# A change to a kernel

A Trainium2 kernel in raw Bass. Each change is traced through the code before it is run; then its result is given, and at the end why.

## The inputs

From the reference program:

~~~python
D_MODEL = 1024
BATCH = 1
SEQ = 256
DEPTH = 1
RET_HEADS = 4
RET_DK = 256
RET_DV = 512
RET_CHUNK = 128
RET_QK_W = RET_HEADS * RET_DK
RET_V_W = RET_HEADS * RET_DV
ATT_GROUPS = ((128, 1), (512, 4), (2048, 16))
N_ATT_GROUPS = len(ATT_GROUPS)
ATT_HEADS_PER_GROUP = 4
ATT_HEAD_DIM = 128
ATT_GROUP_W = ATT_HEADS_PER_GROUP * ATT_HEAD_DIM
N_ATT_HEADS = N_ATT_GROUPS * ATT_HEADS_PER_GROUP
REL_BUCKETS = 32
REL_MAX_DIST = 2048
D_FF = 4 * D_MODEL
N_BRANCHES = 2
RMS_EPS = 1e-6
GN_EPS = 1e-5
ROPE_BASE = 10000.0
IN_SIZES = ([RET_QK_W, RET_QK_W, RET_V_W, RET_V_W]
            + [ATT_GROUP_W] * (3 * N_ATT_GROUPS)
            + [D_MODEL] * N_BRANCHES)
IN_COLS = sum(IN_SIZES)
IN_OFFSETS = [sum(IN_SIZES[:i + 1]) for i in range(len(IN_SIZES) - 1)]
DEPTH_2 = 2
MLA_HEADS = 8
MLA_NOPE = 64
MLA_ROPE = 32
MLA_V = 64
MLA_Q_RANK = 256
MLA_KV_RANK = 128
Q_BLOCK = 128
POS_MAX_OFFSET = 4096
MLSTM_HEADS = 4
MLSTM_DH = 64
MLSTM_CHUNK = 64
M_INIT = -1e30
TOP_K = 2
def setup_inputs(seed=0):
    out = dict(first_inputs(seed))
    for name, value in second_inputs(seed + 1).items():
        if name != "x":
            out[name + "_2"] = value
    return out
def setup_inputs(seed=0):
    import zlib
    import numpy as np
    out = dict(_drawn_inputs(seed))
    spreads = {}
    factors = {'norm1_g': 3.435,
     'ret_gn_g': 5.767,
     'ret_gn_b': 5.675,
     'norm2_g': 2.747,
     'mla_q_norm_2': 8.0,
     'mla_kv_norm_2': 8.0,
     'mlstm_norm_2': 8.0,
     'ssd_conv_b_2': 8.0,
     'ssd_d_2': 8.0,
     'ssd_norm_2': 6.902,
     'router_group_b_2': 8.0,
     'router_expert_b_2': 7.161}
    for name, (base, spread) in spreads.items():
        noise = np.random.default_rng([zlib.crc32(name.encode()), seed]).standard_normal(out[name].shape)
        drawn = base * np.exp(spread * noise) if base else spread * noise
        out[name] = __import__('jax').numpy.asarray(drawn.astype(out[name].dtype))
    for name, factor in factors.items():
        out[name] = (out[name] * factor).astype(out[name].dtype)
    return out
~~~

## The kernel

This version passes the check below. Parts that the changes do not touch are left out, as marked.

~~~python
from contextlib import ExitStack
import concourse.bass as bass
import numpy as np
from concourse import mybir
F32 = mybir.dt.float32
F32R = mybir.dt.float32r
I32 = mybir.dt.int32
ALU = mybir.AluOpType
ACT = mybir.ActivationFunctionType
AX = mybir.AxisListType
P = 128
S = 256
TOK = S // P
D = 1024
KC = D // P
NT = 512
# ... lines 17 to 19 left out
N_AH = len(GROUPS) * AH
BUCKETS, MAX_DIST = 32, 2048
FF_TILES = 4096 // NT
LAYERS = 2
MH, NOPE, ROPE, MV = 8, 64, 32, 64
QD = NOPE + ROPE
# ... lines 26 to 32 left out
ALPHA = (2 * LAYERS) ** 0.25
# ... lines 34 to 58 left out
L_UQ = L_UKV + 1
L_REST = L_UQ + 2
N_POS2 = 3 * UP
L_OUT = L_REST + N_POS2
# ... lines 63 to 65 left out
UNITS = U_LAYERS + LAYERS * L_UNITS
# ... lines 67 to 89 left out
ACC_ATT = 2
ACC_WO = 3
ACC_MLP = 4
ACC_LAYERS = 4
LACC = 2
G_CREDIT = 2
ROW2 = {}
_at = 0
for _n, _w in (("ln1_g", D), ("ln1_b", D), ("ln2_g", D), ("ln2_b", D), ("q_norm", 256), ("kv_norm", 128),
               ("gate_bias", 24), ("a_log", 8), ("d_skip", 4), ("ssd_norm", 256), ("mlstm_norm", 256),
               ("router_b", 20)):
# ... lines 101 to 106 stand in the diff
N_POS = U_ATT_OUT - POS0
PER_GROUP = 3 * UP
def head_at(p, after):
    q = p - after
    g, h = q // PER_GROUP, q % PER_GROUP // 2
    return g * AH + h if q >= 0 and q % 2 == 0 and g < len(GROUPS) and h < AH else None
def turn_at(p):
    g, n = (p + UP) // PER_GROUP, (p + UP) % PER_GROUP
    return (g, n) if n < 4 and g < len(GROUPS) else None
def ring_round(r):
    return r + sum(b <= r for b in ADA_BEFORE)
def ada_round(i):
    return i + ADA_BEFORE[i]
def program(nc, A):
    ctx = ExitStack()
    with ctx:
# ... lines 123 to 126 left out
        def sem(name):
            return ctx.enter_context(nc.semaphore(name))
# ... lines 129 to 136 left out
        x_sb = sb("x_sb", [P, TOK, D])
        mod = sb("mod", [P, 6 * D])
        ident = sb("ident", [P, P])
        arena = sb("arena", [P, 20480])
        scr = sb("scr", [P, 2, 384])
# ... lines 142 to 144 left out
        AC = pb("AC", [P, 4, NT])
        T = pb("T", [P, 2, NT])
        AC_tok = AC[:, :, :].rearrange("p (t c) n -> p t (c n)", t=TOK)
# ... lines 148 to 164 left out
        unit_used = sem("unit_used")
# ... lines 166 to 191 left out
        as_out = sem("as_out")
        aeT_ready = sem("aeT_ready")
        ae_ready = sem("ae_ready")
        ao_ready = sem("ao_ready")
        ao_out = sem("ao_out")
        lse_diff = sem("lse_diff")
        lse_exp = sem("lse_exp")
        gate_read = sem("gate_read")
        norm2_loaded = sem("norm2_loaded")
        cst2_loaded = sem("cst2_loaded")
        normf_loaded = sem("normf_loaded")
# ... lines 203 to 208 stand in the diff
        sp_exp = sem("sp_exp")
        kv_out = sem("kv_out")
        mqkT_ready = sem("mqkT_ready")
        mqkT_out = sem("mqkT_out")
        sx_T = sem("sx_T")
        sx_out = sem("sx_out")
        rows_T = sem("rows_T")
        rows_out = sem("rows_out")
        mmax_ready = sem("mmax_ready")
        meT_ready = sem("meT_ready")
        me_ready = sem("me_ready")
# ... lines 220 to 256 left out
        q_ready = sem("q_ready")
# ... lines 258 to 262 left out
        q_out = sem("q_out")
# ... lines 264 to 271 left out
        kv_ready = sem("kv_ready")
# ... lines 273 to 291 left out
        rel = [W[:, 0:1536], mod[:, 0:1536], arena[:, 18432:19968]]
        rel = [r.rearrange("p (h n) -> p h n", h=AH) for r in rel]
        a_e = arena[:, 9 * 1024:9 * 1024 + 768].rearrange("p (b n) -> p b n", b=2)
        a_eT = [W[:, 1536:1920], mod[:, 1536:1920]]
        amx, anm, aden = sm[:, 64:88], sm[:, 88:112], sm[:, 112:136]
        aM, adiff, afac, aD = sm[:, 136:144], sm[:, 144:168], sm[:, 168:192], sm[:, 192:200]
        P2 = arena[:, 0:5120].rearrange("p (t n) -> p t n", t=TOK)
        HB = arena[:, 5120:7168].rearrange("p (t n) -> p t n", t=TOK)
        WK = 7168
# ... lines 301 to 304 left out
        row2 = {n: mod[:, a:b] for n, (a, b) in ROW2.items()}
        V2 = mod[:, ROWS2 + 8:ROWS2 + 8 + 1024].rearrange("p (t n) -> p t n", t=TOK)
        cvw = sm[:, 400:436]
        cv_w, cv_b = cvw[:, 0:30].rearrange("p (c k) -> p c k", k=CONV), cvw[:, 30:36]
        inv_row = sm[:, 436:452]
        cosM = sm[:, 368:400].rearrange("p (t n) -> p t n", t=TOK)
        sinM = sm[:, 860:892].rearrange("p (t n) -> p t n", t=TOK)
        about_zero, about_mean, norm_eps = [sm[:, a:a + 1] for a in (20, 21, 22)]
        Q = arena[:, WK:WK + 1536].rearrange("p (t n) -> p t n", t=TOK)
        KF = arena[:, WK + 1536:WK + 3072].rearrange("p (t n) -> p t n", t=TOK)
# ... lines 315 to 329 left out
        cbs = [scr[:, :, :].rearrange("p b n -> p (b n)")[:, 0:512], arena[:, WK + 1560:WK + 2072]]
# ... lines 331 to 363 left out
        def done(n):
            return n + SLOTS
        @block.sync
        def _(sp):
            def piece(at, s):
                src = A["w_stream"][at] if isinstance(at, int) else A["w_stream"][bass.ds(at, 1), :, :].rearrange("o p n -> p (o n)")
                sp.dma_start(w_raw[:, s * PIECE:(s + 1) * PIECE, :].rearrange("p u n -> p (u n)"), src).then_inc(raw_landed[s], 16)
            n_ring = RAW // PIECE
            sp.dma_start(ccol, A["c_col"]).then_inc(c_loaded, 16)
            for s in range(n_ring):
                piece(s, s)
                if s == 0:
                    sp.wait_ge(mod_cleared_a, 1)
                    sp.dma_start(mod[0:1, 0:2 * D], A["b_ada"][:, 0:2 * D]).then_inc(ada_b_loaded, 16)
            rounds = sorted([(ada_round(i), "ada", i) for i in range(N_ADA)]
                            + [(ring_round(r), "unit", r) for r in range(ADA_BEFORE[-1] + 1)])
            for (_, kind, k), (at, _, _) in zip(rounds, rounds[1:]):
                for s in range(n_ring):
# ... lines 382 to 384 left out
                    if at == 1 and s == 1:
                        sp.dma_start(x_sb[:, :, :], A["x"].rearrange("b (t p) d -> p (b t) d", p=P)).then_inc(x_loaded, 16)
                        sp.dma_start(W[:, 0:D], A["norm1_g"].partition_broadcast(P)).then_inc(norm1_loaded, 16)
                if at == 1:
                    sp.dma_start(ident[:, :], A["identity"]).then_inc(ident_loaded, 16)
                if at == 2:
                    sp.dma_start(arena[:, 18432:20480], A["const1"]).then_inc(cst_loaded, 16)
                    sp.dma_start(inv_row, A["inv_freq"].partition_broadcast(P)).then_inc(pos_loaded, 16)
                    sp.dma_start(pos_i[:, :], A["pos_col"]).then_inc(pos_loaded, 16)
# ... lines 394 to 397 left out
            for t in range(TOK):
                sp.wait_ge(x_ready, LAYERS * TOK + t + 1)
                sp.dma_start(A["out"][0, t * P:(t + 1) * P, :], x_sb[:, t, :]).then_inc(out_stored, 16)
            sp.wait_ge(out_stored, 16 * TOK)
        @block.gpsimd
        def _(pool):
            pool.memset(mod[:, 2 * D:], 0.0).then_inc(mod_cleared_b, 1)
# ... lines 405 to 414 left out
            with pool.Fori(0, LAYERS) as l:
# ... lines 416 to 429 left out
        def _(act):
            def hi(n, k):
# ... lines 432 to 436 left out
                act.wait_ge(unit_used, n + k + 1)
# ... lines 438 to 441 left out
            def turn_hi(n, dst, c0, nch, free=None):
                for t in range(TOK):
                    act.wait_ge(t_ready, n + t + 1)
                    if free is not None and t == 0:
                        act.wait_ge(unit_used, free)
                    act.activation(dst[:, c0:c0 + nch, t * P:(t + 1) * P],
                                   T[:, t, 0:nch * P].rearrange("p (c n) -> p c n", n=P), ACT.Copy).then_inc(t_hi, 1)
            def down_his(n, k, t, pairs, after=None):
                for q in range(pairs + 1):
                    if q < pairs:
                        turn_hi(t + 2 * q, yT_hi, 2 * (q % 2), 2, done(n + (k + 2 * q - 2)) if q >= 2 else None)
# ... lines 453 to 464 left out
            def activate(kind, n_done):
                act.wait_ge(unit_used, n_done)
# ... lines 467 to 470 left out
            def ffn_step(kind, e, last, n, k, t, ndown):
# ... lines 472 to 475 left out
                for j in range(ahead):
                    if j == UP:
                        activate(kind, done(n + k))
                    hi(n, k + j)
                if ahead <= UP:
                    activate(kind, done(n + k))
            def mod_rows(i):
                act.wait_ge(mod_sum, i + 1)
                v = ADA_ORDER[i]
                act.activation(mod[:, v * D:(v + 1) * D].rearrange("p (b n) -> p b n", b=2), G[:, :, :], ACT.Copy).then_inc(mod_out, 1)
            act.dma_start(onehot, A["onehot"]).then_inc(bias_in_loaded, 16)
            act.dma_start(tab[0:BUCKETS, :], A["rel_bias"]).then_inc(bias_in_loaded, 16)
            act.wait_ge(mod_cleared_b, 1)
            act.dma_start(mod[0:1, 2 * D:], A["b_ada"][:, 2 * D:]).then_inc(ada_b2_loaded, 16)
# ... lines 490 to 506 left out
            act.dma_start(A["rel_scratch"][:, 0:P, :].rearrange("h p n -> p h n"), bias_vec).then_inc(bias_stored, 16)
# ... lines 508 to 510 left out
            act.dma_start(mod[:, 0:2048], A["gn_g"].partition_broadcast(P)).then_inc(gn_g_loaded, 16)
            act.dma_start(W, A["gn_b"].partition_broadcast(P)).then_inc(gn_b_loaded, 16)
            for j in range(N_RET_IN + 1):
# ... lines 514 to 524 left out
                if 8 <= j < N_RET_IN:
                    act.wait_ge(unit_used, done(U_RET_IN + UP * (j + 1)))
# ... lines 527 to 533 left out
            def load_bias(q):
# ... lines 535 to 537 left out
                flat = A["rel_scratch"].rearrange("h p n -> h (p n)")[g * AH:(g + 1) * AH, :]
# ... lines 539 to 545 left out
            for p in range(-UP, N_POS):
# ... lines 547 to 556 left out
                if k is not None:
# ... lines 558 to 560 left out
                    act.activation(a_e[:, k % 2, 0:P], scr[:, k % 2, 0:P], ACT.Exp, bias=anm[:, 2 * k:2 * k + 1],
                                   accum_out=aden[:, 2 * k:2 * k + 1])
                    act.activation(a_e[:, k % 2, P:384], scr[:, k % 2, P:384], ACT.Exp, bias=anm[:, 2 * k + 1:2 * k + 2],
# ... lines 564 to 574 left out
                if j >= 0 and p % UP == UP - 1:
                    act.wait_ge(unit_used, done(U_GATE + UP * (j + 1)))
                    act.activation(tile((1, 2, 4, 5)[j]), (G, AC)[j % 2][:, 0:2, :], ACT.Sigmoid).then_inc(gate_read, 1)
            his(U_ATT_OUT - 1 + SLOTS, U_ATT_OUT + SLOTS)
            act.wait_ge(ao_ready, N_AH)
            act.dma_start(norm2_row, A["norm2_g"].partition_broadcast(P)).then_inc(norm2_loaded, 16)
            down_his(0, U_ATT_OUT, T_ATT, 2)
            down_his(0, U_WO, T_MERGE, 4)
            act.dma_start(arena[:, 17024:18432], A["const2"]).then_inc(cst2_loaded, 16)
            act.dma_start(sel, A["row_select"]).then_inc(cst2_loaded, 16)
            for t in range(TOK):
                root(R_NORM2 + t, var[t])
# ... lines 587 to 592 stand in the diff
            act.wait_ge(ang_ready, 1)
            act.activation(sinM, sm[:, 64:96].rearrange("p (t n) -> p t n", t=TOK), ACT.Sin)
            act.activation(cosM, sm[:, 96:128].rearrange("p (t n) -> p t n", t=TOK), ACT.Sin).then_inc(trig_ready, 1)
            act.wait_ge(cst2_loaded, 32)
            with act.Fori(0, FF_TILES - 2) as e:
                ffn_step("mlp", 0, FF_TILES - 1, e * 8 + U_MLP, 8, e * 2 + T_MLP, 4)
            for e in (FF_TILES - 2, FF_TILES - 1):
                ffn_step("mlp", e, FF_TILES - 1, U_MLP, 8 + 8 * e, T_MLP + 2 * e, 4)
            root(R_FINAL, var[0])
            with act.Fori(0, LAYERS) as l:
                n = l * L_UNITS + U_LAYERS
                t = l * LT + T_LAYERS
                r = l * LR + R_LAYERS
                his(0, SLOTS - 1, n)
                turn_hi_x(t + LT_X, 0)
                his(SLOTS - 1, SLOTS, n)
# ... lines 609 to 617 stand in the diff
                    act.activation(HB[:, tk, 0:256], P2[:, tk, 0:256], ACT.Square, accum_out=sm[:, 200 + tk:201 + tk])
                    i = act.activation(HB[:, tk, 256:384], P2[:, tk, 256:384], ACT.Square, accum_out=sm[:, 202 + tk:203 + tk])
                i.then_inc(mla_sumsq, 1)
                root(r + 1, sm[:, 200:204])
                act.wait_ge(sp_in, l + 1)
                act.wait_ge(rows_loaded, l * 32 + 32)
                act.activation(sp_e, sp_e, ACT.Exp)
                act.activation(ea, row2["a_log"], ACT.Exp).then_inc(sp_exp, 1)
                his(L_UKV, L_REST, n)
                turn_hi(t + LT_MLA, yT_hi, 0, 3)
                his(L_REST, L_REST + 2, n)
                for tk in range(TOK):
                    act.wait_ge(unit_used, done(n + L_UQ))
                    kv = (G if tk == 0 else T)[:, :, :].rearrange("p c (h d) -> p (c h) d", d=NOPE + MV)
                    act.activation(KF[:, tk, :].rearrange("p (h d) -> p h d", d=QD)[:, :, 0:NOPE], kv[:, :, 0:NOPE], ACT.Copy)
                    act.activation(V2[:, tk, :].rearrange("p (h d) -> p h d", d=MV), kv[:, :, NOPE:], ACT.Copy).then_inc(kv_out, 1)
                his(L_REST + 2, L_REST + SLOTS, n)
                def turned(m):
                    qk, tk, hg = m // 4, m // 2 % 2, m % 2
                    act.wait_ge(mqkT_ready, l * 8 + m + 1)
                    act.activation((mqT, mkT)[qk][0:QD, 4 * hg:4 * hg + 4, tk * P:(tk + 1) * P],
                                   T[0:QD, m % 2, :].rearrange("p (c n) -> p c n", n=P), ACT.Copy).then_inc(mqkT_out, 1)
# ... lines 640 to 646 left out
                for p in range(N_POS2 + 1):
                    if p >= 1 and p != N_POS2 - 1:
                        ahead = L_REST + SLOTS + min(p - 1, N_POS2 - 2)
# ... lines 650 to 667 left out
                    if 0 <= h < MH:
                        act.wait_ge(mmax_ready, l * MH + h + 1)
                        if h >= 2:
                            act.wait_ge(meT_ready, l * MH + h - 1)
                        for tk in range(TOK):
                            i = act.activation(me[:, h % 2, tk, :], AC[:, 2, tk * S:(tk + 1) * S], ACT.Exp, scale=QD ** -0.5,
# ... lines 674 to 684 left out
                act.activation(P2[:, :, IN2["z"]:IN2["z"] + 256], P2[:, :, IN2["z"]:IN2["z"] + 256], ACT.Silu).then_inc(conv_act, 1)
# ... lines 686 to 725 left out
                def gate_and_roots(q):
                    if q == 0:
                        act.wait_ge(g_free, l * LM + (G_CREDIT + M_LAYERS + N_IN2))
                        act.activation(P2[:, :, IN2["mo"]:IN2["mo"] + 256], P2[:, :, IN2["mo"]:IN2["mo"] + 256], ACT.Sigmoid).then_inc(lgate, 1)
                    if q == 1:
                        root(r + 2, sm[:, 64:72])
                        root(r + 3, sm[:, 72:76])
                    if q == 4:
                        root(r + 4, var[0])
                down_his(n, L_OUT, t + LT_OUT, 4, gate_and_roots)
                for tk in range(TOK):
                    if tk:
                        root(r + 4 + tk, var[tk])
                    turn_hi_x(t + (LT_X2 + 2 * tk), tk)
# ... lines 740 to 745 stand in the diff
                    for q in range(4):
                        ffn_step("moe", 0, EXPERTS - 1, e4 * 24 + n, L_MOE + 8 + 6 * q, t + LT_MOE + e4 * 8 + 2 * q, 2)
                for e in range(12, EXPERTS):
                    ffn_step("moe", e, EXPERTS - 1, n, L_MOE + 8 + 6 * e, t + LT_MOE + 2 * e, 2)
                root(r + 6, var[0])
            root(R_LAYERS + LAYERS * LR, var[1])
        @block.tensor
        def _(pe):
            def mm3(out, xh, xl, wh, wl, start, stop):
                pe.matmul(out, xh, wh, start=start, stop=False)
                pe.matmul(out, xh, wl, start=False, stop=False)
                return pe.matmul(out, xl, wh, start=False, stop=stop)
            def up_unit(n, k, u, banks):
                pe.wait_ge(lo_ready, n + (k + u + 1))
                s = (k + u) % SLOTS
                for t in range(TOK):
                    for j in range(2):
                        c, w = 2 * u + j, slice(j * NT, (j + 1) * NT)
                        i = mm3(banks[:, t, :], xT_hi[:, c, t * P:(t + 1) * P], xT_lo[:, c, t * P:(t + 1) * P],
                                w_hi[:, s, w], w_lo[:, s, w], c == 0, c == KC - 1)
                i.then_inc(unit_used, 1)
# ... lines 767 to 769 left out
            def up_tile(n, k, u, t, banks, amid=None):
# ... lines 771 to 779 left out
                if t == TOK - 1:
                    i.then_inc(unit_used, 1)
# ... lines 782 to 800 left out
            def down(n, k, nch, first, last, c0=0):
                def step(c, t):
# ... lines 803 to 807 left out
                    if t == TOK - 1:
                        i.then_inc(unit_used, 1)
# ... lines 810 to 849 left out
            def mod_sums(i):
# ... lines 851 to 854 left out
                for b in range(2):
                    k = pe.matmul(G[:, b, :], ones_col.to_broadcast([P, P]), mod[:, v * D + b * NT:v * D + (b + 1) * NT], start=True, stop=True)
# ... lines 857 to 881 left out
            def ret_out(h):
# ... lines 883 to 886 left out
                pe.matmul(AC[:, 2, :], scr[:, b, 0:P], v[:, 0, :], start=True, stop=True)
                pe.matmul(AC[:, 3, :], scr[:, b, P:S], v[:, 0, :], start=True, stop=False)
                pe.matmul(AC[:, 3, :], scr[:, b, S:S + P], v[:, 1, :], start=False, stop=True).then_inc(ro_ready, 1)
# ... lines 890 to 991 left out
            with pe.Fori(0, LAYERS) as l:
# ... lines 993 to 996 left out
                for u in range(UP):
                    if u == UP - 1:
                        pe.wait_ge(cq_ready, l + 1)
                        turn(tb + LT_MLA, P2, 3)
# ... lines 1001 to 1010 left out
                i.then_inc(unit_used, 1)
                pe.wait_ge(g_free, m + 2)
                for c in range(2):
                    pe.wait_ge(lo_ready, n + (L_UQ + c + 1))
                    s = (L_UQ + c) % SLOTS
                    for t in range(TOK):
                        for b, (w0, w1) in enumerate(((0, NT), (NT, MH * QD))):
                            i = mm3(AC[:, 2 * t + b, 0:w1 - w0], yT_hi[:, c, t * P:(t + 1) * P], yT_lo[:, c, t * P:(t + 1) * P],
                                    w_hi[:, s, w0:w1], w_lo[:, s, w0:w1], c == 0, c == 1)
                    i.then_inc(unit_used, 1)
                def running_sums():
                    pe.wait_ge(cum_in, l + 1)
                    cum = AC[:, 3, 0:64].rearrange("p (k n) -> p k n", n=16)
                    pe.matmul(cum[:, 0, :], tri_f, cu[:, 0, :], start=True, stop=True)
                    pe.matmul(cum[:, 1, :], ones, cu[:, 0, :], start=True, stop=False)
                    pe.matmul(cum[:, 1, :], tri_f, cu[:, 1, :], start=False, stop=True)
                    pe.matmul(cum[:, 2, :], tri_b, cu[:, 0, :], start=True, stop=False)
                    pe.matmul(cum[:, 2, :], ones, cu[:, 1, :], start=False, stop=True)
                    pe.matmul(cum[:, 3, :], tri_b, cu[:, 1, :], start=True, stop=True).then_inc(cum_ready, 1)
                def mla_qk_turn(k):
                    qk, tk, hg = k // 4, k // 2 % 2, k % 2
                    pe.wait_ge((q_ready, kv_ready)[qk], l + 1)
                    if k >= 2:
                        pe.wait_ge(mqkT_out, l * 8 + (k - 1))
                    else:
                        pe.wait_ge(kv_out, l * TOK + TOK)
                    for c in range(4):
                        h = 4 * hg + c
                        i = pe.transpose(T[0:QD, k % 2, c * P:(c + 1) * P], (Q, KF)[qk][:, tk, h * QD:(h + 1) * QD], ident[:, :])
                    i.then_inc(mqkT_ready, 1)
                def conv_turn(k):
# ... lines 1042 to 1046 left out
                    for c in range(4):
                        t, ch = (k, c) if k < 2 else (c % 2, 4 + c // 2)
                        a = IN2["xbc"] + ch * P
                        i = pe.transpose(T[:, k % 2, c * P:(c + 1) * P], P2[:, t, a:a + P], ident[:, :])
                    i.then_inc(sx_T, 1)
                def mla_scores(h):
                    if h >= 1:
                        pe.wait_ge(me_ready, l * MH + h)
                    for t in range(TOK):
                        i = pe.matmul(AC[:, 2, t * S:(t + 1) * S], mqT[0:QD, h, t * P:(t + 1) * P], mkT[0:QD, h, :], start=True, stop=True)
                    i.then_inc(ms_ready, 1)
                def mla_turn(h):
                    pe.wait_ge(me_ready, l * MH + (h + 1))
                    if h >= 2:
                        pe.wait_ge(meT_out, l * MH + (h - 1))
# ... lines 1062 to 1066 left out
                def mla_values(h):
                    pe.wait_ge(meT_out, l * MH + (h + 1))
                    if h >= 1:
                        pe.wait_ge(mo_out, l * MH + h)
# ... lines 1071 to 1081 left out
                def row(out, c, mask):
                    pe.matmul(out, sel_r[:, c:c + 1].to_broadcast([32, P]), rowT.unsqueeze(1).to_broadcast([32, TOK, S]), start=True, stop=False)
                    return pe.matmul(out, ident_r, mask, start=False, stop=True)
                def ssd_inputs():
                    pe.wait_ge(conv_act, l + 1)
                    pe.wait_ge(meT_out, l * MH + MH)
# ... lines 1088 to 1096 left out
                            i = pe.matmul(T[:, 1 - g, st * S:(st + 1) * S], xc[:, 2 + g, st * P:(st + 1) * P], xc[:, 4 + g, :],
                                          start=True, stop=True)
                        i.then_inc(scb_ready, 1)
                for p in range(N_POS2 + 3):
                    if p == 0:
                        pe.wait_ge(kv_out, l * TOK + TOK)
                    if p == UP:
                        pe.wait_ge(q_out, l + 1)
                    if p == 2 * UP:
                        pe.wait_ge(g_free, m + 3)
                    if p < N_POS2 - 2:
                        up_unit(n, L_REST + p // UP * UP, p % UP, (G, AC, G)[p // UP])
# ... lines 1109 to 1123 stand in the diff
                    if p == 5:
                        conv_turn(2)
                        pe.wait_ge(sx_out, l * 3 + 2)
                        pe.wait_ge(rows_w, l + 1)
                        for t in range(TOK):
                            i = pe.transpose(T[0:32, 1, t * P:(t + 1) * P], rw[:, t, :], ident[:, :])
                        i.then_inc(rows_T, 1)
                    if 4 <= p < 4 + MH:
                        mla_scores(p - 4)
                    if 6 <= p < 6 + MH:
                        if p == 6:
# ... lines 1135 to 1139 left out
                    if 7 <= p < 7 + MH:
# ... lines 1141 to 1144 left out
                    if p == 8:
                        pe.wait_ge(g_free, m + 4)
                        for t in range(TOK):
                            for c in range(4):
                                a = IN2["mq"] + c * P
                                i = pe.transpose(AC[:, t, c * P:(c + 1) * P], P2[:, t, a:a + P], ident[:, :])
# ... lines 1151 to 1160 left out
                def lstm_values(h):
                    pe.wait_ge(lpT_out, l * LH + (h + 1))
                    a = IN2["mv"] + h * LDH
                    for t in range(TOK):
                        for st in range(TOK):
                            c = st * TOK + t
                            i = pe.matmul(G[:, 0, t * S + h * LDH:t * S + (h + 1) * LDH], lpT[:, h % 2, c * P:(c + 1) * P],
                                          P2[:, st, a:a + LDH], start=st == 0, stop=st == TOK - 1)
# ... lines 1169 to 1176 left out
                def lstm_products(h):
                    if h >= 1:
                        pe.wait_ge(lmul_ready, l * LH + h)
                    else:
                        pe.wait_ge(mo_out, l * MH + MH)
# ... lines 1182 to 1187 left out
                for h in range(LH + 1):
                    if h < LH:
                        if h == 0:
                            pe.wait_ge(me_ready, l * MH + MH)
# ... lines 1192 to 1216 left out
                def router():
# ... lines 1218 to 1222 left out
                    i.then_inc(unit_used, 1)
# ... lines 1224 to 1247 left out
        def _(dve):
# ... lines 1249 to 1290 left out
            def wide(row, t=TOK):
                return row.unsqueeze(1).to_broadcast([P, t, row.shape[1]])
            def read_tile(dst, banks, n_done):
                dve.wait_ge(unit_used, n_done)
                dve.tensor_copy(dst, banks[:, 0:2, :]).then_inc(g_free, 1)
            def norm_scale(sc, A1, g_loaded):
                dve.wait_ge(g_loaded, 16)
                dve.scalar_tensor_tensor(A1, mod[:, sc * D:(sc + 1) * D], 1.0, A1, ALU.add, ALU.mult)
# ... lines 1299 to 1301 left out
            def shifted(t, sh):
                dve.tensor_tensor(h_sb[:, t, :], h_sb[:, t, :], mod[:, sh * D:(sh + 1) * D], ALU.add).then_inc(h_ready, 1)
            def ada(i, s0, s1):
                v = ADA_ORDER[i]
                m = mod[:, v * D:(v + 1) * D]
# ... lines 1307 to 1312 left out
            dve.memset(mod[:, 0:2 * D], 0.0).then_inc(mod_cleared_a, 1)
            dve.memset(sm[:, 892:893], 0.0).then_inc(unit_used, SLOTS)
# ... lines 1315 to 1322 left out
            dve.tensor_copy(tab_bc, tab.unsqueeze(2).to_broadcast([BUCKETS + 1, N_AH, P])).then_inc(tab_wide, 1)
# ... lines 1324 to 1328 left out
            norm_scale(1, W[:, 0:D], norm1_loaded)
            ada(1, 4, 6)
            dve.wait_ge(sumsq_ready, 1)
            rstd(0, sm[:, 16:18], 1.0 / D, 1e-6, lambda: ada(1, 6, KC))
            for t in range(TOK):
                scaled(t, W[:, 0:D])
# ... lines 1335 to 1342 left out
            def rotate(j):
                x = tile(j).rearrange("p t (h x n) -> p t h x n", h=2, x=2)
                x1, x2 = x[:, :, :, 0, :], x[:, :, :, 1, :]
                t1, t2 = [tile(8)[:, a, :].rearrange("p (t h n) -> p t h n", t=TOK, h=2) for a in range(2)]
                c, s = [r.unsqueeze(2).to_broadcast([P, TOK, 2, P]) for r in (cosR, sinR)]
                dep()
                dve.tensor_tensor(t1, x1, s, ALU.mult)
                dve.tensor_tensor(t2, x2, s, ALU.mult)
# ... lines 1351 to 1354 left out
                dve.tensor_tensor(x1, x1, t2, ALU.subtract)
                dve.tensor_tensor(x2, x2, t1, ALU.add).then_inc(rope_done, 1)
                dep()
            def ret_in_tile(j):
                read_tile(tile(j), (G, AC)[j % 2], done(U_RET_IN + (j + 1) * UP))
            def decayed(h):
# ... lines 1361 to 1363 left out
                dve.tensor_tensor(scr[:, h % 2, :], T[:, h % 2, 0:384], decay[:, h, :], ALU.mult).then_inc(rs_out, 1)
            def group_norm(h):
# ... lines 1366 to 1382 left out
                dve.tensor_tensor(o, o, wide(mod[:, cols]), ALU.mult)
# ... lines 1384 to 1415 left out
            read_tile(tile(0), G, done(U_ATT_FIRST + UP))
# ... lines 1417 to 1421 left out
            dve.wait_ge(unit_used, done(U_RET_OUT + 4 * RH))
            dve.tensor_copy(tile(10), acc_ct[:, :, 0, :])
            dve.tensor_copy(tile(11), acc_ct[:, :, 1, :]).then_inc(acc_free, 1)
            read_tile(tile(1), G, done(U_ATT_IN + UP))
            for p in range(-UP, N_POS):
# ... lines 1427 to 1433 left out
                if k is not None:
                    g, h = k // AH, k % AH
                    s = scr[:, k % 2, :]
# ... lines 1437 to 1447 left out
                if p % UP == UP - 1 and p < U_GATE - POS0:
                    j = p // UP + 3
                    read_tile(tile(j), (AC, G)[j % 2], done(POS0 + p + 1))
# ... lines 1451 to 1454 left out
            dve.tensor_tensor(adiff.rearrange("p (g n) -> p g n", g=3), amx.rearrange("p (g n) -> p g n", g=3),
                              aM.unsqueeze(1).to_broadcast([P, 3, 8]), ALU.subtract).then_inc(lse_diff, 1)
# ... lines 1457 to 1463 left out
            dve.tensor_tensor(afac.rearrange("p (g n) -> p g n", g=3), afac.rearrange("p (g n) -> p g n", g=3),
                              aD.unsqueeze(1).to_broadcast([P, 3, 8]), ALU.mult)
# ... lines 1466 to 1480 left out
            def acc_wait(n, n_done, t):
                if t == 0:
                    dve.wait_ge(acc_ready, n)
                else:
                    dve.wait_ge(unit_used, n_done)
# ... lines 1486 to 1488 left out
            for t in range(TOK):
                acc_wait(ACC_ATT, done(U_WO), t)
# ... lines 1491 to 1500 left out
            def gated_residual(g, t):
                tmp = arena[:, 10240:11264]
                dve.tensor_tensor(tmp, AC_tok[:, t, :], mod[:, g * D:(g + 1) * D], ALU.mult)
# ... lines 1504 to 1507 left out
            for t in range(TOK):
                acc_wait(ACC_WO, done(U_MLP), t)
# ... lines 1510 to 1564 left out
            for t in range(TOK):
                acc_wait(ACC_MLP, done(U_LAYERS), t)
# ... lines 1567 to 1570 left out
            def residual(t):
                dve.scalar_tensor_tensor(x_sb[:, t, :], x_sb[:, t, :], ALPHA, AC_tok[:, t, :], ALU.mult, ALU.add)
# ... lines 1573 to 1586 left out
            def rope(x1, x2, t1, t2, c, s):
                dve.tensor_tensor(t1, x1, s, ALU.mult)
                dve.tensor_tensor(t2, x2, s, ALU.mult)
                dep()
                dve.tensor_tensor(x1, x1, c, ALU.mult)
                dve.tensor_tensor(x2, x2, c, ALU.mult)
                dep()
                dve.tensor_tensor(x1, x1, t2, ALU.subtract)
                return dve.tensor_tensor(x2, x2, t1, ALU.add)
            def first_max(v, m, hot):
                dve.tensor_reduce(m, v, AX.X, ALU.max)
                dep()
                dve.tensor_tensor(hot, v, m.to_broadcast([P, TOK, 4]), ALU.is_ge)
# ... lines 1600 to 1604 left out
                dve.tensor_tensor(hot, hot, r_w[:, :, 0:1].to_broadcast([P, TOK, 4]), ALU.is_equal)
                dep()
            with dve.Fori(0, LAYERS) as l:
# ... lines 1608 to 1616 left out
                def in_tile(j):
                    k = L_IN + (j + 1) * UP if j < 2 else L_REST + (j - 1) * UP
                    read_tile(P2[:, :, j * NT:(j + 1) * NT], (G, AC, G, AC, G)[j], n + done(k))
                in_tile(0)
                dep()
                dve.wait_ge(rows_loaded, l * 32 + 32)
                dve.tensor_tensor(GT, P2[:, :, IN2["mg"]:IN2["mg"] + 24], wide(row2["gate_bias"]), ALU.add)
# ... lines 1624 to 1626 left out
                dve.tensor_copy(SI[:, :, 8:16], GT[:, :, 16:24])
                dep()
                dve.scalar_tensor_tensor(sp_e, SI, -1.0, SI, ALU.mult, ALU.min).then_inc(sp_in, 1)
                dve.wait_ge(mla_sumsq, l + 1)
                dve.tensor_scalar(sm[:, 200:202], sm[:, 200:202], 1.0 / 256, 1e-6, ALU.mult, ALU.add)
                rstd(r + 1, sm[:, 202:204], 1.0 / 128, 1e-6)
                dve.reciprocal(sm[:, 200:202], sm[:, 200:202])
                dep()
                for t in range(TOK):
                    dve.scalar_tensor_tensor(P2[:, t, 0:256], P2[:, t, 0:256], sm[:, 200 + t:201 + t], row2["q_norm"], ALU.mult, ALU.mult)
                    i = dve.scalar_tensor_tensor(P2[:, t, 256:384], P2[:, t, 256:384], sm[:, 202 + t:203 + t], row2["kv_norm"], ALU.mult, ALU.mult)
# ... lines 1638 to 1643 stand in the diff
                dve.reciprocal(w_sp, w_sp)
                dep()
                dve.tensor_tensor(z_sp, sp_e, w_sp, ALU.mult)
                dep()
                dve.tensor_tensor(w_sp, z_sp, z_sp, ALU.mult)
                dep()
                dve.tensor_scalar(q_sp, w_sp, 1.0 / 17, 1.0 / 15, ALU.mult, ALU.add)
                dep()
                for k in (13, 11, 9, 7, 5, 3, 1):
                    dve.tensor_tensor(q_sp, q_sp, w_sp, ALU.mult)
                    dep()
                    dve.tensor_scalar(q_sp, q_sp, 1.0 / k, None, ALU.add)
                    dep()
                dve.scalar_tensor_tensor(q_sp, q_sp, 2.0, z_sp, ALU.mult, ALU.mult)
                dep()
                dve.scalar_tensor_tensor(SP, SI, 0.0, q_sp, ALU.max, ALU.add)
# ... lines 1660 to 1683 stand in the diff
                                    AC[:, 3, 32 * d:32 * d + 32].rearrange("p (t k d h) -> p t k d h", t=TOK, k=2, d=2)[:, :, :, d, :])
                dep()
                for d in range(2):
                    dve.tensor_tensor(rows16[:, :, 4 * d:4 * d + 4], GT[:, :, 8 * d:8 * d + 4], cs[:, :, 4 * d:4 * d + 4], ALU.subtract)
                dve.tensor_copy(rows16[:, :, 8:16], cs[:, :, 8:16])
                dve.tensor_scalar(ncs.rearrange("p (t c) -> p t c", t=TOK), cs[:, :, 8:16], -1.0, None, ALU.mult)
                dep()
                dve.tensor_copy(rw[:, :, 0:16].bitcast(F32R), rows16)
                dep()
                dve.tensor_tensor(rw[:, :, 16:32], rows16, rw[:, :, 0:16], ALU.subtract).then_inc(rows_w, 1)
                in_tile(2)
                def mla_max(h):
                    dve.wait_ge(ms_ready, l * MH + (h + 1))
                    dve.tensor_reduce(mmax[:, 2 * h:2 * h + 2], AC[:, 2, :].rearrange("p (t n) -> p t n", t=TOK), AX.X, ALU.max)
                    dep()
                    dve.tensor_scalar(mnm[:, 2 * h:2 * h + 2], mmax[:, 2 * h:2 * h + 2], -QD ** -0.5, None, ALU.mult).then_inc(mmax_ready, 1)
                def mla_eT(h):
                    dve.wait_ge(meT_ready, l * MH + (h + 1))
                    if h >= 2:
                        dve.wait_ge(mo_ready, l * MH + (h - 1))
                    dve.tensor_copy(meT[:, h % 2, :], T[:, h % 2, :]).then_inc(meT_out, 1)
                def mla_out(h):
                    dve.reciprocal(mrden[:, 2 * h:2 * h + 2], mden[:, 2 * h:2 * h + 2])
                    dep()
                    dve.wait_ge(mo_ready, l * MH + (h + 1))
                    dve.tensor_tensor(HB[:, :, h * MV:(h + 1) * MV], AC[:, 3, 0:2 * MV].rearrange("p (t n) -> p t n", t=TOK),
                                      mrden[:, 2 * h:2 * h + 2].unsqueeze(2).to_broadcast([P, TOK, MV]), ALU.mult).then_inc(mo_out, 1)
# ... lines 1711 to 1732 left out
                for p in range(4, N_POS2 + 4):
# ... lines 1734 to 1739 left out
                    if 8 <= p < 8 + MH:
                        mla_out(p - 8)
                    if 4 <= p < 4 + MH:
                        mla_max(p - 4)
                    if 6 <= p < 6 + MH:
# ... lines 1745 to 1754 left out
                for d in range(2):
                    dve.tensor_tensor(xdt[:, :, d, :].rearrange("p t (h n) -> p t h n", h=SH), xh,
                                      SP[:, :, 8 + 4 * d:12 + 4 * d].unsqueeze(3).to_broadcast([P, TOK, SH, SP_]), ALU.mult)
# ... lines 1758 to 1792 left out
                dve.tensor_tensor(cen8, num, lsum.unsqueeze(2).to_broadcast([P, 8, LDH]), ALU.add)
# ... lines 1794 to 1798 left out
                dve.tensor_tensor(cen8, cen8, sm[:, 64:72].unsqueeze(2).to_broadcast([P, 8, LDH]), ALU.mult)
# ... lines 1800 to 1804 left out
                dve.tensor_tensor(HB[:, :, 512:768], cen2, P2[:, :, IN2["mo"]:IN2["mo"] + 256], ALU.mult).then_inc(lstm_ready, 1)
                dve.wait_ge(sy_ready, l * SH + SH)
                ysh = ys.rearrange("p t (h n) -> p t h n", h=SH)
                dve.tensor_tensor(ysh, xh, row2["d_skip"].unsqueeze(1).unsqueeze(3).to_broadcast([P, TOK, SH, SP_]), ALU.mult)
                dep()
                dve.tensor_tensor(ys, ys, G[:, 1, :].rearrange("p (t n) -> p t n", t=TOK), ALU.add)
                dep()
                dve.tensor_tensor(ys, ys, P2[:, :, IN2["z"]:IN2["z"] + 256], ALU.mult)
                dep()
                dve.tensor_tensor(ysq, ys, ys, ALU.mult)
                dep()
                dve.tensor_reduce(sm[:, 72:76], ysq.rearrange("p t (g n) -> p (t g) n", g=SG), AX.X, ALU.add)
                rstd(r + 3, sm[:, 72:76], 1.0 / P, 1e-6)
                ysg = ys.rearrange("p t (g n) -> p (t g) n", g=SG)
                dve.tensor_tensor(ysg, ysg, sm[:, 72:76].unsqueeze(2).to_broadcast([P, 4, P]), ALU.mult)
                dep()
                dve.tensor_tensor(HB[:, :, 768:1024], ys, wide(row2["ssd_norm"]), ALU.mult).then_inc(heads_ready, 1)
                down_los(tb + LT_OUT, 2, 4)
# ... lines 1823 to 1828 stand in the diff
                dve.tensor_copy(logitsT, AC[0:EGROUPS + EXPERTS, 0, 0:S]).then_inc(logits_out, 1)
                dve.wait_ge(logits_ready, l + 1)
                dve.tensor_tensor(rlog, AC[:, 1, 0:TOK * 32].rearrange("p (t n) -> p t n", t=TOK)[:, :, 0:EGROUPS + EXPERTS], wide(row2["router_b"]), ALU.add).then_inc(g_free, 1)
                dep()
                first_max(rlog[:, :, 0:4], r_m[:, :, 0:1], r_g)
                dve.tensor_tensor(rt_e[:, :, 0:4], rlog[:, :, 0:4], r_m[:, :, 0:1].to_broadcast([P, TOK, 4]), ALU.subtract)
                dve.tensor_tensor(r_pr, rlog[:, :, 4:20].rearrange("p t (g e) -> p t g e", g=EGROUPS),
                                  r_g.unsqueeze(3).to_broadcast([P, TOK, EGROUPS, EPG]), ALU.mult)
                dep()
                dve.tensor_reduce(r_el, r_pr.rearrange("p t g e -> p t e g"), AX.X, ALU.add)
                dep()
                first_max(r_el, r_m[:, :, 0:1], r_1)
# ... lines 1841 to 1851 left out
                dve.tensor_tensor(r_2, r_2, rt_e[:, :, 4:5].to_broadcast([P, TOK, 4]), ALU.mult)
# ... lines 1853 to 1855 left out
                dve.tensor_tensor(r_1, r_1, r_w[:, :, 2:3].to_broadcast([P, TOK, 4]), ALU.mult)
                dep()
                dve.tensor_tensor(comb.rearrange("p (t g e) -> p t g e", t=TOK, g=EGROUPS),
                                  r_g.unsqueeze(3).to_broadcast([P, TOK, EGROUPS, EPG]),
                                  r_1.unsqueeze(2).to_broadcast([P, TOK, EGROUPS, EPG]), ALU.mult)
                dep()
                def moe_hidden(e0, e):
                    dve.wait_ge(act_out, l * EXPERTS + e0 + (FF_TILES + e + 1))
                    for t in range(TOK):
                        i = dve.scalar_tensor_tensor(moe_h[:, t, :], ffn_a[:, t, :], comb[:, bass.ds(e0 + (t * EXPERTS + e), 1)],
# ... lines 1866 to 1876 left out
                for t in range(TOK):
                    acc_wait(l * LACC + (ACC_LAYERS + 2), n + done(L_UNITS), t)
# ... lines 1879 to 1884 left out
            normed(R_LAYERS + LAYERS * LR, 1, "ln2_g", "ln2_b", x_ready)
# ... lines 1886 to 1899 left out
def weight_stream(a):
# ... lines 1901 to 1905 left out
    for l in range(LAYERS):
        w = a["w_in_2"][l]
        at, sizes = {}, (("cq", 256), ("ckv", 128), ("kr", 32), ("mq", 256), ("mk", 256), ("mv", 256), ("mo", 256),
# ... lines 1909 to 1913 left out
        first = padded(np.concatenate([at[k] for k in ("cq", "ckv", "kr", "mg", "dt")], axis=1), NT)
# ... lines 1915 to 1918 left out
        parts.append(padded(a["mla_w_uq_2"][l].reshape(2, P, MH * QD), UNIT))
        parts.append(tiles[2 * UP:])
        parts.append(down_units(a["w_out_2"][l]))
        we = a["router_expert_w_2"][l].transpose(1, 0, 2).reshape(D, EXPERTS)
# ... lines 1923 to 1927 left out
    ada = a["w_ada"][0].reshape(KC, P, N_ADA, D).transpose(2, 0, 1, 3)
# ... lines 1929 to 1936 left out
def shape_constants():
# ... lines 1938 to 1964 left out
    hr = ROPE // 2
    inv_freq = f(10000.0) ** (-np.arange(0, ROPE, 2, dtype=f) / f(ROPE))
    return {"identity": np.eye(P, dtype=f), "const1": const1, "onehot": onehot.reshape(BUCKETS + 1, -1), "const2": const2,
            "row_select": select, "inv_freq": inv_freq.astype(f).reshape(hr)}
def kernel(**inputs):
    import concourse.bacc as bacc
    from concourse.bass_utils import run_bass_kernel_spmd
    a = {k: np.asarray(v) for k, v in inputs.items()}
    arrays = shape_constants()
    arrays["w_stream"] = weight_stream(a)
    arrays["c_col"] = a["c"].reshape(KC, P).T
    arrays["x"] = a["x"]
    arrays["rel_bias"] = a["rel_bias"]
    arrays["b_ada"] = a["b_ada"]
    for name, src in (("norm1_g", "norm1_g"), ("norm2_g", "norm2_g"), ("norm_f_g", "norm_f_g"), ("gn_g", "ret_gn_g"), ("gn_b", "ret_gn_b")):
        arrays[name] = a[src].reshape(-1)
    arrays["pos_col"] = a["positions_2"].reshape(TOK, P).T
    rows = [np.concatenate([a[n][l].reshape(-1) for n in
# ... lines 1983 to 1992 stand in the diff
    A["rel_scratch"] = nc.dram_tensor("rel_scratch", (N_AH, P + 1, NT), F32, kind="Internal").ap()
    A["out"] = nc.dram_tensor("out", a["x"].shape, F32, kind="ExternalOutput").ap()
    program(nc, A)
    r = run_bass_kernel_spmd(nc, [arrays], core_ids=[0])
    return r.results[0]["out"]
~~~

## The check

Each version is built for the chip and then run in the instruction-level simulator with its race detector on. The run must end, and the outputs must be finite and agree with the reference within bounds. A version can fail by a data race, a semaphore race, a deadlock, NaN or inf, wrong values, a read of memory that it has not written, or a refusal by the build. The simulator fills memory that was never written with NaN and refuses most reads of bytes that still belong to an earlier tile.

## Change 1, to the kernel above

~~~diff
--- before.py
+++ after.py
@@ -101,6 +101,7 @@
     ROW2[_n] = (_at, _at + _w)
     _at += _w
 ROWS2 = _at
+LN_ROWS = 4 * D
 IN2 = {"cq": 0, "ckv": 256, "kr": 384, "mg": 416, "dt": 432, "xbc": 512, "z": 1280,
        "mq": 1536, "mk": 1792, "mv": 2048, "mo": 2304}
 POS0 = U_ATT_IN + 2 * UP
@@ -203,6 +204,7 @@
         ang_ready = sem("ang_ready")
         trig_ready = sem("trig_ready")
         rows_loaded = sem("rows_loaded")
+        ln_rows_loaded = sem("ln_rows_loaded")
         g_free = sem("g_free")
         mla_sumsq = sem("mla_sumsq")
         sp_in = sem("sp_in")
@@ -587,6 +589,8 @@
                 turn_hi_x(T_H2 + 2 * t, t)
             act.wait_ge(h_ready, 2 * TOK)
             act.dma_start(row2["ln2_g"], A["norm_f_g"].partition_broadcast(P)).then_inc(normf_loaded, 16)
+            act.dma_start(mod[:, LN_ROWS:ROWS2], A["rows2"][0, LN_ROWS:ROWS2].partition_broadcast(P)).then_inc(rows_loaded, 16)
+            act.dma_start(cvw, A["conv_col"][0]).then_inc(rows_loaded, 16)
             his(U_MLP + 4, U_MLP + 7)
             activate("mlp", done(U_MLP + UP))
             his(U_MLP + 7, U_MLP + 8)
@@ -609,9 +613,8 @@
                 root(r, var[1])
                 turn_hi_x(t + (LT_X + 2), 1)
                 act.wait_ge(x_ready, l * TOK + TOK)
-                act.dma_start(mod[:, 0:ROWS2], A["rows2"][bass.ds(l, 1), :].rearrange("o n -> (o n)").partition_broadcast(P))\
-                   .then_inc(rows_loaded, 16)
-                act.dma_start(cvw, A["conv_col"][bass.ds(l, 1), :, :].rearrange("o p n -> p (o n)")).then_inc(rows_loaded, 16)
+                act.dma_start(mod[:, 0:LN_ROWS], A["rows2"][bass.ds(l, 1), 0:LN_ROWS].rearrange("o n -> (o n)").partition_broadcast(P))\
+                   .then_inc(ln_rows_loaded, 16)
                 his(SLOTS, 2 * SLOTS, n)
                 act.wait_ge(g_free, l * LM + (G_CREDIT + M_LAYERS + 1))
                 for tk in range(TOK):
@@ -740,6 +743,9 @@
                 his(L_MOE + 3, L_MOE + 6, n)
                 act.wait_ge(gexp_in, l + 1)
                 act.activation(rt_e, rt_e, ACT.Exp).then_inc(gexp_out, 1)
+                act.dma_start(mod[:, LN_ROWS:ROWS2], A["rows2"][bass.ds(l + 1, 1), LN_ROWS:ROWS2].rearrange("o n -> (o n)").partition_broadcast(P))\
+                   .then_inc(rows_loaded, 16)
+                act.dma_start(cvw, A["conv_col"][bass.ds(l + 1, 1), :, :].rearrange("o p n -> p (o n)")).then_inc(rows_loaded, 16)
                 activate("moe", done(n + L_MOE + UP))
                 his(L_MOE + 6, L_MOE + 8, n)
                 with act.Fori(0, 3) as e4:
@@ -1109,15 +1115,14 @@
                     elif p < N_POS2 + 2:
                         half = p - (N_POS2 - 2)
                         up_tile(n, L_REST + N_POS2 - UP, UP - 2 + half // TOK, half % TOK, G)
-                    if p == 0:
-                        pe.wait_ge(q_out, l + 1)
-                        running_sums()
                     if p in (1, 2):
                         mla_qk_turn(2 * p - 2)
                         mla_qk_turn(2 * p - 1)
                     if p == 3:
                         for k in range(4, 8):
                             mla_qk_turn(k)
+                        pe.wait_ge(q_out, l + 1)
+                        running_sums()
                     if p == 4:
                         conv_turn(0)
                         conv_turn(1)
@@ -1638,6 +1643,24 @@
                 i.then_inc(cq_ready, 1)
                 lo(tb + LT_MLA, yT_hi, yT_lo, 0, 3)
                 in_tile(1)
+                dve.wait_ge(unit_used, n + done(L_REST))
+                for t in range(TOK):
+                    i = dve.tensor_copy(Q[:, t, :], AC_tok[:, t, 0:MH * QD])
+                i.then_inc(q_out, 1)
+                dep()
+                qh = Q.rearrange("p t (h d) -> p t h d", d=QD)
+                t1, t2 = [scr[:, b, 0:256].rearrange("p (t h n) -> p t h n", t=TOK, h=MH) for b in range(2)]
+                hr = ROPE // 2
+                rope(qh[:, :, :, NOPE:NOPE + hr], qh[:, :, :, NOPE + hr:QD], t1, t2,
+                     *[v.unsqueeze(2).to_broadcast([P, TOK, MH, hr]) for v in (cosM, sinM)]).then_inc(q_ready, 1)
+                dep()
+                kr = P2[:, :, IN2["kr"]:IN2["kr"] + ROPE]
+                rope(kr[:, :, 0:hr], kr[:, :, hr:ROPE], scr[:, 0, 0:32].rearrange("p (t n) -> p t n", t=TOK),
+                     scr[:, 1, 0:32].rearrange("p (t n) -> p t n", t=TOK), cosM, sinM)
+                dep()
+                dve.wait_ge(kv_out, l * TOK + TOK)
+                dve.tensor_copy(KF.rearrange("p t (h d) -> p t h d", d=QD)[:, :, :, NOPE:QD],
+                                kr.unsqueeze(2).to_broadcast([P, TOK, MH, ROPE])).then_inc(kv_ready, 1)
                 dve.wait_ge(sp_exp, l + 1)
                 dve.tensor_scalar(w_sp, sp_e, 2.0, None, ALU.add)
                 dep()
@@ -1660,24 +1683,6 @@
                 dep()
                 dve.tensor_scalar(cu[:, :, 0:8], SP[:, :, 0:8], -1.0, None, ALU.mult)
                 dve.scalar_tensor_tensor(cu[:, :, 8:16], SP[:, :, 8:16], -1.0, wide(ea), ALU.mult, ALU.mult).then_inc(cum_in, 1)
-                dve.wait_ge(unit_used, n + done(L_REST))
-                for t in range(TOK):
-                    i = dve.tensor_copy(Q[:, t, :], AC_tok[:, t, 0:MH * QD])
-                i.then_inc(q_out, 1)
-                dep()
-                qh = Q.rearrange("p t (h d) -> p t h d", d=QD)
-                t1, t2 = [scr[:, b, 0:256].rearrange("p (t h n) -> p t h n", t=TOK, h=MH) for b in range(2)]
-                hr = ROPE // 2
-                rope(qh[:, :, :, NOPE:NOPE + hr], qh[:, :, :, NOPE + hr:QD], t1, t2,
-                     *[v.unsqueeze(2).to_broadcast([P, TOK, MH, hr]) for v in (cosM, sinM)]).then_inc(q_ready, 1)
-                dep()
-                kr = P2[:, :, IN2["kr"]:IN2["kr"] + ROPE]
-                rope(kr[:, :, 0:hr], kr[:, :, hr:ROPE], scr[:, 0, 0:32].rearrange("p (t n) -> p t n", t=TOK),
-                     scr[:, 1, 0:32].rearrange("p (t n) -> p t n", t=TOK), cosM, sinM)
-                dep()
-                dve.wait_ge(kv_out, l * TOK + TOK)
-                dve.tensor_copy(KF.rearrange("p t (h d) -> p t h d", d=QD)[:, :, :, NOPE:QD],
-                                kr.unsqueeze(2).to_broadcast([P, TOK, MH, ROPE])).then_inc(kv_ready, 1)
                 dve.wait_ge(cum_ready, l + 1)
                 for d in range(2):
                     dve.tensor_copy(cs.rearrange("p t (k d h) -> p t k d h", k=2, d=2)[:, :, :, d, :],
@@ -1823,6 +1828,8 @@
                 for t in range(TOK):
                     acc_wait(l * LACC + (ACC_LAYERS + 1), n + done(L_ROUTER), t)
                     residual_stats(t, (lambda: lo_x(tb + LT_X2, 0)) if t == 1 else None)
+                    if t == 0:
+                        dve.wait_ge(ln_rows_loaded, l * 16 + 16)
                     normed(r + 4 + t, t, "ln1_g", "ln1_b", x2_ready)
                 lo_x(tb + (LT_X2 + 2), 1)
                 dve.wait_ge(unit_used, n + done(L_MOE))
@@ -1983,10 +1990,10 @@
                             ("ln1_g_2", "ln1_b_2", "ln2_g_2", "ln2_b_2", "mla_q_norm_2", "mla_kv_norm_2", "mlstm_gate_bias_2",
                              "ssd_dt_bias_2", "ssd_a_log_2", "ssd_d_2", "ssd_norm_2", "mlstm_norm_2", "router_group_b_2",
                              "router_expert_b_2")]) for l in range(LAYERS)]
-    arrays["rows2"] = np.stack(rows)
+    arrays["rows2"] = np.stack(rows + rows[-1:])
     conv = [np.concatenate([a["ssd_conv_w_2"][l].T.reshape(XBC_CH, P, CONV).transpose(1, 0, 2).reshape(P, -1),
                             a["ssd_conv_b_2"][l].reshape(XBC_CH, P).T], axis=1) for l in range(LAYERS)]
-    arrays["conv_col"] = np.stack(conv)
+    arrays["conv_col"] = np.stack(conv + conv[-1:])
     arrays = {n: np.ascontiguousarray(v) for n, v in arrays.items()}
     nc = bacc.Bacc("TRN2", target_bir_lowering=False, num_devices=1)
     A = {n: nc.dram_tensor(n, v.shape, mybir.dt.from_np(v.dtype), kind="ExternalInput").ap() for n, v in arrays.items()}
~~~

### Trace

1. Hunks in order.
 - `LN_ROWS = 4 * D`: 4096, a split point inside `mod`.
 - New semaphore `ln_rows_loaded`.
 - ACT before the MLP: two DMAs into `mod[:, LN_ROWS:ROWS2]` and `cvw`, each `rows_loaded` +16.
 - ACT at layer start: loads only `mod[:, 0:LN_ROWS]`, `ln_rows_loaded` +16.
 - ACT after `gexp_in`: two DMAs for layer l+1, `rows_loaded` +32.
 - PE: `running_sums` (AC bank 3) goes from p=0 to p=3, after the K turns.
 - DVE: the Q copy, both ropes and the KF copy move ahead of the softplus block; the old copy is removed.
 - DVE: waits on `ln_rows_loaded` before the first `normed` with `ln1_g`.
 - Host: `rows2` and `conv_col` gain a third, repeated row.

2. Sizes. `ROWS2` = 4096 + 256 + 128 + 24 + 8 + 4 + 256 + 256 + 20 = 5048. The early DMA fills `mod[:, 4096:5048]`; `V2` starts at 5056, so they are disjoint. The four LN rows occupy exactly 0:4096. The prelude's source `A["rows2"][0, LN_ROWS:ROWS2]` is one-dimensional and 952 wide before `partition_broadcast(P)`, and the destination is 952 wide too. `A["conv_col"][0]` is [128, 36], as is `sm[:, 400:436]`. Shapes agree.

3. Does `bass.ds(l + 1, 1)` run out of bounds? `l` is 0 or 1, so the index is 1 or 2. `np.stack(rows + rows[-1:])` has three rows, and `conv + conv[-1:]` likewise. Index 2 exists; its data has no reader. Closed.

4. Does the prelude DMA overwrite live modulation? Columns 4096:5120 are vector 4. `norm_scale(1, ...)` makes vector 1 a scale, and `gated_residual` takes a gate by index; six vectors in shift, scale, gate order make vector 4 the second scale. `norm_scale` reads it before `scaled` and `shifted`, and `shifted` increments `h_ready`. The DMA follows `act.wait_ge(h_ready, 2 * TOK)`. The second gate, 5120:6144, is untouched. The call of the second norm is left out, but vector 4's use as its scale precedes the fourth `h_ready`. `cvw` at `sm` 400:436 overlaps none of the printed slices (`sinM` 860:892, `cosM` 368:400, `inv_row` 436:452, angles 64:128). Whether the omitted angle code uses 400:436 is not shown.

5. `rows_loaded` counts. Prelude: 32. Layer 0 waits `l * 32 + 32` = 32 on ACT and DVE. Layer 0's prefetch brings it to 64; layer 1 waits for 64. Layer 1's prefetch brings it to 96, which nothing printed waits for. Both DMAs of a pair share the semaphore, and the Trainium skill's page on DMA warns that an intermediate value does not say which bytes landed. Each printed wait needs the full sum of everything issued so far, so it cannot pass on partial sums. Could layer 0's prefetch satisfy layer 0's wait? It is issued only after `gexp_in`, far past the ACT and DVE waits. Closed.

6. Does the prefetch overwrite rows still being read? Printed readers in layer l: `q_norm`, `kv_norm`, `gate_bias`, `a_log`, `d_skip`, `ssd_norm`, then `router_b`. The last is read in `rlog` ahead of `first_max`, followed by `rt_e` on DVE, which the exponent on ACT consumes after `gexp_in`. DVE is a strict FIFO and a `dep()` stands after `rlog`. ACT's read of `a_log` signals `sp_exp`, which DVE waited for long before. The conv taps are consumed before the SSD output that reaches the router through `heads_ready`. Order holds for the printed readers.

7. `ln_rows_loaded`: one DMA per layer, values 16 and 32; DVE waits for `l * 16 + 16` at t=0 before `normed(... "ln1_g", "ln1_b" ...)`. The `ln2` readers come later on the same queue. The DMA stays behind `act.wait_ge(x_ready, l * TOK + TOK)`, which follows the previous layer's last `normed`. No printed read of columns 0:4096 in the layer stands before the wait.

8. DVE order now: `in_tile(1)`, wait `done(L_REST)`, Q copies, `q_out`, ropes, wait `kv_out`, KF, then `sp_exp` and softplus. Can that lock? PE needs `g_free` m+2 before the Q units; `in_tile(1)` gives it first. ACT's kv copies need `done(n + L_UQ)`, a unit before Q. ACT raises `sp_exp` before it reaches them. So each DVE wait is on work that precedes it.

9. PE by hand. p=0: waits `kv_out`, `up_unit` into G. p=1: `mla_qk_turn(0)` and (1) need `q_ready`; DVE gives it without anything from p>0. p=2: turns 2 and 3. p=3: turns 4 to 7 need `kv_ready`, also ahead of softplus. Then `q_out`, `cum_in`, `running_sums`. `cum_in` needs only softplus, which has no PE wait. DVE next waits `cum_ready`, writes `rows_w`, and does `in_tile(2)`, which needs the G tile of p=0..3, complete. p=5 waits `rows_w`; p=8 waits `g_free` m+3. No cycle among these. ACT's lines 640 to 667 are partly left out; the order of the PE turns ACT answers is unchanged, and nothing that ACT is shown waiting for falls between.

10. PSUM. The Q tile lies in AC banks 0 to 3. p=0..3 units write G and the turns write T, so AC keeps Q while DVE copies. `running_sums` waits `q_out` before bank 3; both Q copies complete in FIFO order before that increment. At p=4 `up_unit` writes AC banks 0 and 1 and `mla_scores(0)` bank 2, while DVE reads `cum` in bank 3: different banks. The next bank 3 writer, `mla_values(0)`, waits `meT_out`, which DVE raises after the `cs` copies. The several `start=True` groups in bank 3 run one after another on disjoint columns, each finished before the next opens, so the skill's PSUM warning about two open groups does not bite. Closed.

11. Is some buffer now live across the moved block? The ropes write `scr` 0:256 of both halves, and Q stays live until turns 0 to 3. Across it now live `sp_e`, `SI` and `ea`; afterwards `w_sp`, `z_sp`, `q_sp` are written while PE may read Q. Their addresses are in the omitted lines. `cu`, `SP` and `GT` were live across the old position too, so their coexistence with Q and `scr` was needed there. KF is excluded for the temporaries that ran beside ACT's KF copies. For the small `sp` tiles a collision with `scr` or Q is neither shown nor ruled out.

12. Neighbours. After `cum_in` DVE meets `wait_ge(cum_ready)`, which itself implies that `cu` was read by PE. The KF copy precedes `w_sp`, with no shared printed operand. `kr` is P2 384:416; PE's turn for the MLA reads columns 0:384, and `GT` took 416:440. `qh`, `t1` and `t2` are defined and used inside the moved block. No operand changes engine or memory.

13. Forecast: a pass is likeliest. The riskiest new access is the prefetch over `mod[:, 4096:5048]`, closed by `act.wait_ge(gexp_in, l + 1)` after the `router_b` read; next is the bank 3 reuse, closed by the `q_out` wait before `running_sums`. The remaining doubt is the unseen placement of the softplus tiles and of `sm` 400:436, where a collision would show first as a data race or wrong values.

Verdict before the run: it passes the check (chance of passing: 80 in 100).

### Result

The version failed with a semaphore race.

~~~text
SemaphoreRace: The program ends on core 0 but no engine of the core is ordered after these semaphore increments. Wait for each on core 0 before the program ends (a plain Pool drain also waits for Pool's own DMAs):
  semaphore $162 rows_loaded: Activation (I-1806) (incremented it to 80), Activation (I-1811) (incremented it to 96)
~~~

## Trying a fix

The message says that `rows_loaded` is raised to 80 by Activation I-1806 and to 96 by I-1811 with no engine ordered after either. The prelude pair brings it to 32, layer 0's prefetch pair to 64 and layer 1's pair to 80 and 96. The largest printed wait is `l * 32 + 32`, which is 64 at l = 1. The `rows_loaded` DMAs that the change added after `gexp_out` set this off: layer 1 loads a third row that no layer consumes. Step 5 noted the unwaited 96 but closed the point. A repair must count all 96 before the program ends. The end of the sync queue already waits for `out_stored`, so the wait fits there and holds up no work. `ln_rows_loaded` ends at 32, which DVE waits for in layer 1, so it needs none.

~~~diff
--- before.py
+++ after.py
@@ -402,4 +402,5 @@
                 sp.dma_start(A["out"][0, t * P:(t + 1) * P, :], x_sb[:, t, :]).then_inc(out_stored, 16)
             sp.wait_ge(out_stored, 16 * TOK)
+            sp.wait_ge(rows_loaded, 32 * (LAYERS + 1))
         @block.gpsimd
         def _(pool):
~~~

The new wait is for 32 * 3 = 96, the full sum of the six increments, so SP is ordered after both named DMAs. It cannot lock: ACT issues them inside the layer loop without anything from SP's end, and no work follows the wait. The remaining risk is a second fault that this message hid, such as wrong values or an overlap among the moved softplus and rope buffers whose addresses are left out. Chance of passing: 88 in 100.

The patched version passed the check.

The pass confirms that the wait for 96 leaves no increment of `rows_loaded` dangling; the patched version was not run on a chip. It cures the fault and keeps the whole change, though the last, unread load is still made. "A repair must count all 96" is too strong: a repair that skipped the last trip's pair would leave 64, which is already waited for. The end of ACT's program is another place for the wait.

## Why change 1 failed

The rule comes from the message: before the program ends, some engine must be ordered after every increment that a DMA makes. In the kernel before the change the loads stood at layer start, and the same layer's waits met both totals. Fetching one layer ahead left the last trip's pair with no consumer.

Whether a chip would be harmed was not tested: the row fetched last is never used, and no run here was on a chip.

The trace in hindsight. Step 5 went wrong. It counted correctly, "Layer 1's prefetch brings it to 96, which nothing printed waits for", and went on to ask only whether a wait could pass too early. It took for granted that an increment nobody waits for is harmless. Step 3 likewise stopped at "its data has no reader", although a transfer without a reader has no wait forced by use.

The printed code hinted at the rule: SP ends with `sp.wait_ge(out_stored, 16 * TOK)`, a wait whose only purpose is completion before the end. ACT's program ended, after its loop, with `root(R_LAYERS + LAYERS * LR, var[1])` and no such wait.

Step 13 then ranked the prefetch as the riskiest access, but for overwriting `mod`, not for its completion. The 5048 columns and the `ln_rows_loaded` values 16 and 32 hold up.

To carry over. When a load inside a loop is moved to prefetch the next trip, compare the semaphore's final total with the largest value that any engine waits for; unless the last trip's prefetch is skipped, some engine must be ordered after its increments before the program ends, for example by a wait for the final total.
